# A change to a kernel

A Trainium2 kernel in raw Bass. Each change is traced through the code before it is run; then its result is given, and at the end why.

## The inputs

From the reference program:

~~~python
D_MODEL = 1024
BATCH = 1
SEQ = 512
DEPTH = 1
DEC_BATCH = 8
DEC_SEQ = 1
PAST_LEN = 256
PAGE_SIZE = 128
MIX_W = D_MODEL
GROUP_W = MIX_W // 4
POOL_W = GROUP_W
POOL_WINDOWS = (2, 4, 8, 16)
POOL_GROUP = POOL_W // len(POOL_WINDOWS)
POOL_KEEP = max(POOL_WINDOWS) - 1
RG_W = GROUP_W
RG_HEADS = 4
RG_BLOCK = RG_W // RG_HEADS
RG_CONV = 4
RG_C = 8.0
HEAD_DIM = 64
N_HEADS = GROUP_W // HEAD_DIM
N_KV = 2
GQA = N_HEADS // N_KV
CMP_BLOCK = 32
CMP_STRIDE = 16
SEL_BLOCK = 64
SEL_TOPK = 16
WINDOW = 512
Q_BLOCK = 128
SC_W = GROUP_W
SC_CONV = 3
N_GROUPS = 4
EXP_PER_GROUP = 8
N_EXPERTS = N_GROUPS * EXP_PER_GROUP
TOP_E = 2
D_EXPERT = 512
MOE_BLOCK = 128
EPS = 1e-6
SPLIT_SIZES = (POOL_W, RG_W, RG_W, N_HEADS * HEAD_DIM, 6 * N_KV * HEAD_DIM, 3 * N_HEADS, 3 * SC_W)
N_IN = sum(SPLIT_SIZES)
kernel_name = 'hymba_pool_rglru_nsa_shortconv_hmoe_step'
~~~

The reference program's inputs, by name, type and shape:

~~~text
x_prompt: float32 [1, 512, 1024]
x_sample: float32 [8, 1, 1024]
cache_nsa: float32 [1, 20, 128, 4, 2, 64]
state_win_kv: float32 [1, 8, 256, 2, 2, 64]
state_pool: float32 [1, 8, 15, 256]
state_rg_conv: float32 [1, 8, 3, 256]
state_rg_h: float32 [1, 8, 256]
state_sc_conv: float32 [1, 8, 2, 256]
page_table: int32 [8, 2]
norm_mix_g: float32 [1, 1024]
w_in: float32 [1, 1024, 2572]
pool_w: float32 [1, 4, 64, 64]
pool_scale: float32 [1, 256]
rg_conv_w: float32 [1, 4, 256]
rg_conv_b: float32 [1, 256]
rg_w_a: float32 [1, 4, 64, 64]
rg_b_a: float32 [1, 256]
rg_w_x: float32 [1, 4, 64, 64]
rg_b_x: float32 [1, 256]
rg_lambda: float32 [1, 256]
nsa_phi: float32 [1, 2, 2048, 64]
nsa_phi_b: float32 [1, 2, 64]
nsa_qk_g: float32 [1, 4, 64]
sc_conv_w: float32 [1, 3, 256]
sc_conv_b: float32 [1, 256]
mix_out_g: float32 [1, 1024]
w_out: float32 [1, 1024, 1024]
norm_ffn_g: float32 [1, 1024]
router_group_w: float32 [1, 1024, 4]
router_group_b: float32 [1, 4]
router_expert_w: float32 [1, 1024, 32]
router_expert_b: float32 [1, 32]
exp_w_gu: float32 [1, 32, 1024, 1024]
exp_w_down: float32 [1, 32, 512, 1024]
~~~

## The kernel

This version passes the check below. Parts that the changes do not touch are left out, as marked.

~~~python
import concourse.bass as bass
from concourse import mybir
from contextlib import ExitStack
F32 = mybir.dt.float32
BF16 = mybir.dt.bfloat16
I32 = mybir.dt.int32
U32 = mybir.dt.uint32
ALU = mybir.AluOpType
ACT = mybir.ActivationFunctionType
X_AXIS = mybir.AxisListType.X
D = 1024
SEQ = 512
NS = 8
T = SEQ + NS
HALF = T // 2
PAST = 256
PAGE = 128
GW = 256
HD = 64
NTILE = 5
KC = D // 128
POOL_KEEP = 15
RG_KEEP = 3
SC_KEEP = 2
N_CMP_P = SEQ // 16
N_CMP_S = PAST // 16
N_CHUNK = N_CMP_P + NS * N_CMP_S
# ... lines 28 to 31 left out
GU_PARTS = 4
ROUNDS = -(-T // CAP)
EPS = 1e-6
# ... lines 35 to 38 left out
W_SLOTS = 4
W_LAST = 256 + 12
NORM_STEP = 8
N_PAIR = 16
TILES = [4, 0, 1, 2, 3]
PROJ_TILES = [0, 4, 1, 2, 3]
PAGE_BUFS = 4
SAMPLES_AT = {1: (0,), 2: (1, 2), 3: (3, 4, 5), "end": (6, 7)}
ROWS = [128] * 4 + [NS]
COL = [0, 128, 256, 384, SEQ]
P_POOL_SCALE, P_CONV_W, P_CONV_B, P_BA, P_BX, P_LAM = 0, 2, 10, 12, 14, 16
P_SC_W, P_SC_B, P_OUT_G, P_PHI_B, P_QG, P_KCG, P_FFN_G, P_ROWS = 18, 24, 26, 34, 36, 37, 38, 46
def psum_jobs():
    jobs, turn = [], [0]
    def take(name, bank=None):
        if bank is None:
            bank = turn[0] % 6
            turn[0] += 1
        jobs.append((name, bank))
    def feature(g, halves=(0, 1)):
# ... lines 59 to 68 stand in the diff
        if i < 4:
            take(f"B{i}")
# ... lines 71 to 74 left out
        if last is not None:
            take(f"K{last}")
            if last < 4:
                take(f"R{last}")
        for b in SAMPLES_AT.get(i, ()):
# ... lines 80 to 85 stand in the diff
        take(f"sR{b}")
# ... lines 87 to 94 stand in the diff
    take("VT")
# ... lines 96 to 99 left out
    feature("R")
    take("PT")
# ... lines 102 to 107 stand in the diff
        take(n)
# ... lines 109 to 119 left out
        for kv in range(2):
# ... lines 121 to 125 left out
        for kv in range(2):
# ... lines 127 to 155 left out
def layer_kernel(nc, a, o):
    jobs = psum_jobs()
    bank_of, turn_of, uses = {}, {}, [0] * 8
    for name, bank in jobs:
# ... lines 160 to 162 left out
    with ctx:
# ... lines 164 to 167 left out
        class Region:
            def __init__(self, name, floats):
                self.t, self.n, self.at = sb(name, [128, floats]), floats, 0
            def cut(self, floats, pattern=None, **dims):
                assert self.at + floats <= self.n, (self.at, floats, self.n)
                v = self.t[:, self.at:self.at + floats]
                self.at += floats
                return v.rearrange(pattern, **dims) if pattern else v
            def rewind(self, at=0):
                self.at = at
        reg_a = Region("reg_a", 12288)
        reg_b = Region("reg_b", 12288)
        reg_x = Region("reg_x", 5120)
        reg_h = Region("reg_h", 5120)
# ... lines 182 to 188 stand in the diff
        xn = reg_h.cut(5120, "p (t d) -> p t d", t=5)
        xnT = reg_b.cut(8 * T, "p (c t) -> p c t", c=8)
# ... lines 191 to 193 left out
        rows = reg_h.cut(2560, "p (t f) -> p t f", t=5)
        win = reg_h.cut(1280, "p (t f) -> p t f", t=5)
# ... lines 196 to 209 stand in the diff
        vw_cache = reg_a.cut(2048, "p (b g f) -> p b g f", b=NS, g=2)
        smp_kT = [reg_a.cut(514, "p (r t) -> p r t", r=2) for _ in range(2)]
        reg_b.at = 6208
        q_masked = reg_b.cut(NS * 32)
        p_masked = reg_b.cut(4 * NS * 32)
        smp_p = reg_b.cut(2 * 257, "p (r t) -> p r t", r=2)
        smp_pc = reg_b.cut(16)
        smp_pc3 = reg_b.cut(128, "p (b c) -> p b c", b=NS)
        smp_pcT = reg_b.cut(32)
        smp_diag = reg_b.cut(64, "p (r t) -> p r t", r=2)
        smp_new = reg_b.cut(64, "p (r t) -> p r t", r=2)
        smp_o = reg_b.cut(64)
        smp_o2 = reg_b.cut(64)
# ... lines 223 to 228 stand in the diff
        cmp_s = reg_b.cut(512, "p (u c) -> p u c", u=16)
        page_k += [reg_b.cut(768, "p (g f) -> p g f", g=2) for _ in range(PAGE_BUFS // 2)]
        win_k += [reg_b.cut(256, "p (g f) -> p g f", g=2) for _ in range(PAGE_BUFS // 2)]
        reg_x.rewind()
        u_ext = reg_x.cut(2 * (POOL_KEEP + SEQ), "p (j t) -> p j t", j=2)
        r_ext = reg_x.cut(2 * (RG_KEEP + SEQ), "p (j t) -> p j t", j=2)
        c_ext = reg_x.cut(2 * (SC_KEEP + SEQ), "p (j t) -> p j t", j=2)
        u_smp = reg_x.cut(16, "p (j t) -> p j t", j=2)
        r_smp = reg_x.cut(16, "p (j t) -> p j t", j=2)
# ... lines 238 to 271 left out
        scale = reg_h.cut(20)
# ... lines 273 to 291 left out
        ident = small.cut(128)
        ones = small.cut(128)
# ... lines 294 to 304 left out
        params = small.cut(P_ROWS)
# ... lines 306 to 312 left out
        kv_of_row = small.cut(2)
# ... lines 314 to 316 left out
        rt_w = small.cut(KC * 36, "p (c e) -> p c e", c=KC)
        rt_b = small.cut(36)
# ... lines 319 to 324 stand in the diff
        hrs = small.cut(40, "p (t h) -> p t h", t=5)
        gates = small.cut(60, "p (t h) -> p t h", t=5)
# ... lines 327 to 329 left out
        smx = small.cut(3)
        ssum = small.cut(3)
# ... lines 332 to 352 left out
        bank = [ctx.enter_context(nc.psum_tensor(f"bank{i}", [128, 512], F32)) for i in range(8)]
# ... lines 354 to 356 left out
        bank_read = [sem(f"bank_read{i}") for i in range(8)]
# ... lines 358 to 373 stand in the diff
        smp_loaded = [sem(f"smp_loaded{i}") for i in range(PAGE_BUFS)]
# ... lines 375 to 377 left out
        down_loaded = [[sem(f"down_loaded{i}_{half}") for half in range(2)] for i in range(3)]
        x_gathered = [sem(f"x_gathered{i}") for i in range(2)]
        y_scattered = [sem(f"y_scattered{i}") for i in range(2)]
        def claim(eng, job):
            if turn_of[job]:
                eng.wait_ge(bank_read[bank_of[job]], turn_of[job])
            return bank[bank_of[job]]
        def filled(ins, job):
            ins.then_inc(bank_full[bank_of[job]], 1)
        def taken(eng, job):
            eng.wait_ge(bank_full[bank_of[job]], turn_of[job] + 1)
            return bank[bank_of[job]]
        def copied(ins, job):
            ins.then_inc(bank_read[bank_of[job]], 1)
        def drained(eng, job):
            eng.wait_ge(bank_read[bank_of[job]], turn_of[job] + 1)
# ... lines 394 to 400 left out
            def link(ins):
                count[0] += 1
                ins.then_inc(S[s], 1)
                eng.wait_ge(S[s], count[0])
# ... lines 405 to 417 left out
        @block.sync
# ... lines 419 to 425 stand in the diff
                width = W_LAST if n == W_SLOTS - 1 else 256
                eng.dma_start(w_last if n == W_SLOTS - 1 else w_slot[n], w_in[:, :, off:off + width]).then_inc(w_loaded[n], 16)
            eng.dma_start(par_rows[P_POOL_SCALE:P_POOL_SCALE + 2, :], a["pool_scale"].rearrange("l (j p) -> (l j) p", p=128)).then_inc(S["par_loaded"], 16)
            eng.dma_start(par_rows[P_CONV_W:P_CONV_W + 8, :], a["rg_conv_w"].rearrange("l k (j p) -> (l k j) p", p=128)).then_inc(S["par_loaded"], 16)
# ... lines 430 to 434 left out
            for half in range(2):
                lo = 64 * half
                eng.dma_start(par_rows[P_PHI_B:P_PHI_B + 2, lo:lo + 64], a["nsa_phi_b"].rearrange("l c d -> (l c) d")).then_inc(S["par_loaded"], 16)
# ... lines 438 to 441 left out
            eng.dma_start(st_pool[:, :], a["state_pool"].rearrange("l b k c -> (l b k) c")).then_inc(S["states_loaded"], 16)
# ... lines 443 to 452 stand in the diff
                eng.dma_start(pool_w[lo:lo + 64, j, lo:lo + 64], a["pool_w"][0, k]).then_inc(S["blocks_loaded"], 16)
# ... lines 454 to 456 left out
            for b in range(NS):
                k = b % PAGE_BUFS
                if b >= PAGE_BUFS:
                    eng.wait_ge(bank_full[bank_of[f"sK{b - PAGE_BUFS}"]], turn_of[f"sK{b - PAGE_BUFS}"] + 1)
# ... lines 461 to 468 stand in the diff
            readers = ["A3", "A3", "B3", "C3", "FU11", "FX11"]
# ... lines 470 to 476 left out
            eng.dma_start(rt_b[:, 0:4], a["router_group_b"].rearrange("l d -> (l d)").partition_broadcast(128)).then_inc(S["rtw_loaded"], 16)
# ... lines 478 to 484 stand in the diff
            eng.dma_start(o["rows_p"].rearrange("l b (t p) c k d -> p (l b t) (c k d)", p=128), rows[:, 0:4, :]).then_inc(S["rows_stored"], 16)
            eng.dma_start(o["rows_s"].rearrange("l b t c k d -> (l b t) (c k d)"), rows[0:NS, 4, :]).then_inc(S["rows_stored"], 16)
            eng.dma_start(o["win_p"].rearrange("l b (t p) c k d -> p (l b t) (c k d)", p=128), win[:, 0:4, :]).then_inc(S["rows_stored"], 16)
            eng.dma_start(o["win_s"].rearrange("l b t c k d -> (l b) t (c k d)")[:, PAST - 1, :], win[0:NS, 4, :]).then_inc(S["rows_stored"], 16)
            eng.wait_ge(bank_full[bank_of["FB11"]], turn_of["FB11"] + 1)
            for half in range(2):
                src = a["w_out"].rearrange("l (c p) n -> p (l c) n", p=128)[:, :, 512 * half:512 * half + 512]
# ... lines 492 to 543 left out
            eng.sem_inc(S["outputs_done"], 1)
# ... lines 545 to 548 left out
        def _(eng):
# ... lines 550 to 562 left out
            eng.sem_inc(S["blocks_zeroed"], 1)
# ... lines 564 to 655 left out
# ... lines 656 to 668 stand in the diff
                    if e:
                        eng.wait_ge(y_scattered[(e - 1) % 2], 16 * N_EXP * r + 32 * ((e + 1) // 2))
                        eng.sem_inc(S["scatter_asked"], 1)
                    add_rows(e)
                for b in range(2):
                    eng.wait_ge(y_scattered[b], 16 * N_EXP * (r + 1))
                    eng.sem_inc(S["scatter_asked"], 1)
                eng.sem_inc(S["round_scattered"], 1)
        @block.scalar
# ... lines 678 to 691 stand in the diff
                    eng.wait_ge(bank_full[bank_of["xTb3"]], turn_of["xTb3"] + 1)
# ... lines 693 to 698 stand in the diff
                    copy(rows[0:NS, 4, 256:512], ps[64:64 + NS, 0:256])
# ... lines 700 to 712 stand in the diff
                if i == 4:
                    eng.wait_ge(S["params_made"], 1)
                v = ps[:, 0:4 * r].rearrange("p (g t) -> p g t", g=4)
                eng.activation(qT[:, :, c:c + r], v[:, 0:2, :], ACT.Copy, scale=qg_scaled)
# ... lines 717 to 726 stand in the diff
                    drained(eng, "K4")
                copy(smp_kT[b % 2][:, :, 256:257], kT[:, :, SEQ + b:SEQ + b + 1])
# ... lines 729 to 743 left out
            eng.activation(gates[:, 0:4, :], gates[:, 0:4, :], ACT.Tanh, scale=0.5)
            eng.activation(gates[0:NS, 4, :], gates[0:NS, 4, :], ACT.Tanh, scale=0.5).then_inc(S["gates_tanh"], 1)
# ... lines 746 to 756 stand in the diff
# ... lines 757 to 776 left out
            eng.sem_inc(S["f_copied"], 1)
            for r in range(3):
# ... lines 779 to 785 stand in the diff
            eng.wait_ge(S["cmp_max"], 1)
            eng.activation(cmp_s, cmp_s, ACT.Exp).then_inc(S["cmp_exp"], 1)
# ... lines 788 to 947 left out
        def _(eng):
            def mm(out, lhsT, rhs, start, stop):
                return eng.matmul(out, lhsT, rhs, start=start, stop=stop, skip_group_check=True)
# ... lines 951 to 968 stand in the diff
# ... lines 969 to 972 left out
            def project(i):
                for name, slots in (("A", (0, 1)), ("B", (2,)), ("C", (3,))):
                    ps = claim(eng, f"{name}{i}")
                    for k, w in enumerate(slots):
# ... lines 977 to 979 left out
                        width = weights.shape[2]
# ... lines 981 to 983 left out
            def turn_qk(n):
# ... lines 985 to 993 left out
                if i < 4:
                    ps = claim(eng, f"R{i}")
                    turn(ps[:, 0:128], rows[:, i, 0:128])
                    filled(turn(ps[:, 128:256], rows[:, i, 128:256]), f"R{i}")
            def sample_scores(b):
# ... lines 999 to 1005 stand in the diff
                    filled(ins, "SW")
                else:
                    ins.then_inc(S["sample_scores"], 1)
            def sample_keys(b):
# ... lines 1010 to 1017 stand in the diff
                    turn(ps[:, 128 * g:128 * g + 128], page_k[b % PAGE_BUFS][:, g, 256:384])
# ... lines 1019 to 1025 left out
            for n, i in enumerate(PROJ_TILES):
# ... lines 1027 to 1042 left out
                if n:
# ... lines 1044 to 1049 stand in the diff
            sample_scores(NS - 1)
# ... lines 1051 to 1064 stand in the diff
                for j in halves_of:
                    halves = [claim(eng, f"F{g}{j}{h}") for h in range(2)]
                    for c in range(KC):
                        w = w_slot[n % W_SLOTS][:, c, 128 * j:128 * j + 128]
                        for h in range(2):
# ... lines 1070 to 1075 stand in the diff
            features("X")
# ... lines 1077 to 1084 left out
            ps2 = [claim(eng, f"cp{kv}") for kv in range(2)]
# ... lines 1086 to 1101 left out
            filled(mm(claim(eng, "pn")[0:NS, 0:64], row_of_sample[0:32, :], smp_diag[0:32].rearrange("p r t -> p (r t)"), True, True), "pn")
            drained(eng, "PT")
# ... lines 1104 to 1118 stand in the diff
            ps = claim(eng, "RGs")
# ... lines 1120 to 1282 left out
            def slot_table(made):
# ... lines 1284 to 1286 left out
                ins.then_inc(S["table_made"], 1)
            def gate_table():
                eng.wait_ge(S["gates_made"], 1)
                for m_ in range(10):
                    ins = mm(bank[0][:, 64:256], in_slot[:, m_ // 2, m_ % 2, :], scale_ids[:, m_ // 2, m_ % 2].rearrange("p f e -> p (f e)"), m_ == 0, m_ == 9)
# ... lines 1292 to 1298 stand in the diff
                ins.then_inc(S["xe_turned"], 1)
# ... lines 1300 to 1341 left out
        @block.vector
# ... lines 1343 to 1360 stand in the diff
                drained(eng, "params")
# ... lines 1362 to 1388 left out
                eng.sem_inc(S["params_made"], 1)
            eng.wait_ge(S["kg_loaded"], 16)
            for n, i in enumerate(PROJ_TILES):
# ... lines 1392 to 1412 left out
                if n == 2:
                    drained(eng, "K4")
                    for kv in range(2):
                        lo = 64 * kv
                        for g in range(2):
                            first = 2 * kv + g
# ... lines 1419 to 1436 stand in the diff
            link(eng.reciprocal(kc_sq, kc_sq))
            link(stt(kcT, kcT, params[:, P_KCG:P_KCG + 1], kc_sq, ALU.mult, ALU.mult))
            eng.tensor_copy(kc_a[:, 0:128].rearrange("p (h c) -> p h c", h=4), vcT[:, 0:32].unsqueeze(1).to_broadcast([128, 4, 32])).then_inc(S["kc_made"], 1)
# ... lines 1440 to 1445 left out
            copied(ins, "VT")
# ... lines 1447 to 1453 stand in the diff
                for i in range(4):
# ... lines 1455 to 1486 left out
            tt(cmp_s, cmp_s, cmp_w.unsqueeze(2).to_broadcast([128, 16, 32]), ALU.mult).then_inc(S["cmp_scaled"], 1)
            eng.memset(u_ext[:, :, 0:POOL_KEEP], 0.0)
# ... lines 1489 to 1505 stand in the diff
            for k, win_len in enumerate((2, 4, 8, 16)):
                lo, j = 64 * (k % 2), k // 2
# ... lines 1508 to 1523 stand in the diff
                taps = keep + 1
                w = [params[:, w_at + 2 * k + j:w_at + 2 * k + j + 1] for k in range(taps)]
                bias = params[:, b_at + j:b_at + j + 1]
                old = st_misc[j][:, old_at:old_at + NS * keep].rearrange("p (b k) -> p b k", k=keep)
                ts(out[:, j, 0:SEQ], ext[:, j, 0:SEQ], w[0], bias, ALU.mult, ALU.add)
                link(ts(out[:, j, SEQ:T], old[:, :, 0], w[0], bias, ALU.mult, ALU.add))
                for k in range(1, taps):
# ... lines 1531 to 1536 stand in the diff
# ... lines 1537 to 1541 left out
# ... lines 1542 to 1550 stand in the diff
# ... lines 1551 to 1754 left out
                eng.tensor_copy(slot_no, row).then_inc(S["idx_steps"], 1)
                eng.wait_ge(S["idx_steps"], steps + 1)
                stt(slot_v[:, 0], tile, 128.0, slot_no, ALU.mult, ALU.add).then_inc(S["idx_steps"], 1)
# ... lines 1758 to 1777 left out
            eng.sem_inc(S["idx_made"], 1)
# ... lines 1779 to 1798 left out
            eng.sem_inc(S["round_open"], 1)
# ... lines 1800 to 1813 left out
                eng.tensor_reduce(slot_scale, bank[0][:, 64:256].rearrange("p (x f e) -> p x e f", x=2, f=3), X_AXIS, ALU.add).then_inc(S["slot_gates_made"], 1)
# ... lines 1815 to 1824 left out
                eng.tensor_copy(row_of, row_next).then_inc(S["idx_made"], 1)
                eng.sem_inc(S["round_open"], 1)
# ... lines 1827 to 1839 left out
    arrays, ins, outs = {}, {}, {}
# ... lines 1841 to 1843 left out
        ins[name] = nc.dram_tensor(f"in_{name}", arr.shape, mybir.dt.from_np(arr.dtype), kind="ExternalInput").ap()
# ... lines 1845 to 1849 left out
~~~

## The check

Each version is built for the chip and then run in the instruction-level simulator with its race detector on. The run must end, and the outputs must be finite and agree with the reference within bounds. A version can fail by a data race, a semaphore race, a deadlock, NaN or inf, wrong values, a read of memory that it has not written, or a refusal by the build. The simulator fills memory that was never written with NaN and refuses most reads of bytes that still belong to an earlier tile. The race detector takes semaphore waits and drains, with what follows from them, as order. Queue order serves between TensorE's matmuls and transposes, except in the row-tile case below; on another engine it does not order a compute instruction's write after an earlier compute instruction's read, whatever the distance. It also counts as data races, when nothing orders them, two engines on one PSUM bank and 32-partition quadrant, reads included; two matmuls from different row tiles of one tiling mode into one bank and quadrant; and two Pool instructions in which different Q7 cores both read or both write the same 16 partitions, the cores being counted from each operand's start partition. A wait on an engine's compute instruction covers its earlier compute instructions. Most reads of SBUF or PSUM bytes last written under another tensor's name are refused, padding included.

## Change 1, to the kernel above

~~~diff
--- before.py
+++ after.py
@@ -59,10 +59,11 @@
         for j in halves:
             take(f"F{g}{j}0")
             take(f"F{g}{j}1")
-    take("xT4")
+    take("gain")
     for i in range(4):
         take(f"xTa{i}")
         take(f"xTb{i}")
+    take("xT4")
     last = None
     for i in PROJ_TILES:
         take(f"A{i}")
@@ -80,6 +81,7 @@
             take(f"sR{b}")
             take(f"sK{b}")
         last = i
+    take("RS")
     take("K3")
     take("R3")
     for b in SAMPLES_AT["end"]:
@@ -87,8 +89,8 @@
         take(f"sK{b}")
     take("SS", 6)
     take("SW", 7)
-    for n in ("CK0", "CK1", "CV0", "CV1"):
-        take(n)
+    take("CK")
+    take("CV")
     feature("U")
     take("CN")
     feature("X")
@@ -102,6 +104,7 @@
     take("pn")
     take("SO")
     feature("Z")
+    take("SOs")
     feature("C", [0])
     take("RGs")
     for n in ("RA0", "RX0", "RA1", "RX1"):
@@ -182,7 +185,7 @@
         reg_y = Region("reg_y", 4352)
         reg_w = Region("reg_w", 8288)
         reg_q = Region("reg_q", 2080)
-        small = Region("small", 2399)
+        small = Region("small", 2407)
         gu_w = [r.t[:, 0:8192].rearrange("p (c n) -> p c n", c=8) for r in (reg_a, reg_b, reg_w)]
         down_w = [r.t[:, at:at + 4096].rearrange("p (s c n) -> p s c n", s=2, c=2) for r, at in ((reg_a, 8192), (reg_b, 8192), (reg_h, 0))]
         x_in = reg_x.cut(5120, "p (t d) -> p t d", t=5)
@@ -196,14 +199,16 @@
         ynsa = reg_h.cut(1280, "p (t f) -> p t f", t=5)
         qT = reg_q.cut(2 * T, "p (g t) -> p g t", g=2)
         kT = reg_q.cut(2 * T, "p (r t) -> p r t", r=2)
-        raw = reg_x.t[:, :].rearrange("p (c t) -> p c t", c=2)
-        gain_mix = reg_y.cut(D)
+        raw = reg_x.t[:, :].rearrange("p (c k t) -> p c k t", c=2, k=2)
+        gain_rows = reg_y.cut(128)[0:KC]
+        root_diag = reg_y.cut(512, "p (t n) -> p t n", t=4)
         par_rows = reg_y.cut(128)[0:P_ROWS]
         st_rows = reg_y.cut(GW)[0:48]
         st_pool = reg_y.cut(GW)[0:120]
         qn_buf = [reg_b.t[:, 4160 + 512 * k:4672 + 512 * k] for k in range(2)]
         sq_buf = [reg_b.t[:, 5184 + 512 * k:5696 + 512 * k] for k in range(2)]
-        phi = reg_a.cut(4096, "p (c j h n) -> p c j h n", c=2, j=16, h=2)
+        phi = reg_a.cut(2048, "p (c j h n) -> p c j h n", c=2, j=8, h=2)
+        reg_a.at = 4096
         page_k = [reg_a.cut(768, "p (g f) -> p g f", g=2) for _ in range(PAGE_BUFS // 2)]
         win_k = [reg_a.cut(256, "p (g f) -> p g f", g=2) for _ in range(PAGE_BUFS // 2)]
         vs_cache = reg_a.cut(2048, "p (b g f) -> p b g f", b=NS, g=2)
@@ -223,6 +228,7 @@
         kc_a = reg_b.cut(N_CHUNK)
         kcT = reg_b.cut(N_CHUNK)
         kc_sq = reg_b.cut(N_CHUNK)
+        smp_part, part_sel = kc_sq[:, 0:128], kc_sq[:, 128:160]
         vcT = reg_b.cut(N_CHUNK)
         vc_smp = reg_b.cut(128)
         vc_blk = reg_b.cut(256)
@@ -319,6 +325,7 @@
         kg = small.cut(128, "p (r d) -> p r d", r=2)
         sumsq = small.cut(8)
         x1_sq = small.cut(10, "p (t h) -> p t h", t=5)
+        gain_col = small.cut(KC)
         gain_x = small.cut(8, "p (s c) -> p s c", s=2)
         rstd = small.cut(8)
         hss = small.cut(40, "p (t h) -> p t h", t=5)
@@ -358,16 +365,16 @@
         names = """par_loaded gain_loaded gainf_loaded states_loaded blocks_loaded phi_loaded pages_loaded
             kg_loaded wout_loaded rtw_loaded
             vcache_loaded consts_made vector_chain pool_chain
-            xsq_done rstd_asked rstd_made xn_made hss_made hrs_made qk_normed gates_tanh gates_raw
-            rows_stored states_stored params_made sp_exp_asked sp_exp sample_scores q_masked_made
+            xsq_done rstd_asked rstd_made xn_made root_spread hss_made hrs_made qk_normed gates_tanh gates_raw
+            rows_stored states_stored params_made sp_exp_asked sp_exp sample_scores q_masked_made smp_parts
             kc_copied kc_sum kc_made smax_made sp_scaled smp_o_made smp_o_moved
             u_copied pool_pad pool_d f_copied conv_made rg_t2 rg_sqrt h_made sc_z sc_b
             att_max att_pv cmp_max cmp_exp cmp_scaled yn_made yn_ss yn_rs yn_scaled sq_made nrm_made tails_made
             tails_stored x1_ss x1_asked x1_rs rtw_scaled x_reloaded yT_ready routed kc_squared yn_sq
             rt_d rt_exp mask_made rounds_made
             xe_turned xe_made gu_done silu_done hid_made xt_turned hT_made down_done y_copied
-            ffn_in_stored in_slot_made table_made idx_steps idx_made next_at scatter_asked gather_asked round_scattered round_open
-            gates_made gates_tabled xe_arrived slot_gates_made x1_stored outputs_done ident_made blocks_zeroed x1_smp""".split()
+            ffn_in_stored in_slot_made table_made idx_steps idx_made next_at scatter_asked round_scattered round_open
+            gates_made gates_tabled slot_gates_made x1_stored outputs_done ident_made blocks_zeroed x1_smp""".split()
         S = {n: sem(n) for n in names}
         x_loaded = [sem(f"x_loaded{i}") for i in range(NTILE)]
         w_loaded = [sem(f"w_loaded{i}") for i in range(W_SLOTS)]
@@ -419,7 +426,7 @@
         def _(sp_eng):
             eng = sp_eng
             eng.dma_start(x_in[0:NS, 4, :], xs_dram).then_inc(x_loaded[4], 16)
-            eng.dma_start(gain_mix, a["norm_mix_g"].rearrange("l d -> (l d)").partition_broadcast(128)).then_inc(S["gain_loaded"], 16)
+            eng.dma_start(gain_rows, a["norm_mix_g"].rearrange("l (c p) -> (l c) p", p=128)).then_inc(S["gain_loaded"], 16)
             for i in range(4):
                 eng.dma_start(x_in[:, i, :], x_dram[:, i, :]).then_inc(x_loaded[i], 16)
             for n, off in enumerate(W_CHUNKS[:W_SLOTS]):
@@ -443,10 +450,10 @@
             eng.dma_start(kg[:, :, :], a["nsa_qk_g"].rearrange("l r d -> (l r) d")[2:4].partition_broadcast(128)).then_inc(S["kg_loaded"], 16)
             eng.dma_start(pages[:, :], a["page_table"].rearrange("b n -> (b n)").unsqueeze(0)).then_inc(S["pages_loaded"], 16)
             for c in range(2):
-                for kv in range(2):
+                for odd in range(2):
                     for half in range(2):
-                        src = a["nsa_phi"].rearrange("l c (h j d) n -> d (l c h) j n", h=2, d=HD)[:, 2 * c + half]
-                        eng.dma_start(phi[64 * kv:64 * kv + 64, c, :, kv ^ half, :], src).then_inc(S["phi_loaded"], 16)
+                        src = a["nsa_phi"][0, c].rearrange("(h j o d) n -> h o d j n", h=2, o=2, d=HD)[half, odd]
+                        eng.dma_start(phi[64 * odd:64 * odd + 64, c, :, half, :], src).then_inc(S["phi_loaded"], 16)
             eng.wait_ge(S["blocks_zeroed"], 1)
             for k in range(4):
                 lo, j = 64 * (k % 2), k // 2
@@ -461,8 +468,9 @@
                 for g in range(2):
                     page = eng.value_load(pages[0:1, 2 * b + g:2 * b + g + 1], min_val=0, max_val=cache.shape[0] // PAGE - 1)
                     rows_of_page = cache[bass.ds(page * PAGE, PAGE)]
-                    eng.dma_start(page_k[k][:, g, :], rows_of_page[:, 0:384]).then_inc(smp_loaded[k], 16)
-                    eng.dma_start(vs_cache[:, b, g, :], rows_of_page[:, 384:512]).then_inc(S["vcache_loaded"], 16)
+                    pairs = rows_of_page.rearrange("(m o) f -> m o f", o=2)
+                    eng.dma_start(page_k[k][64 * g:64 * g + 64, :, :], pairs[:, :, 0:384]).then_inc(smp_loaded[k], 16)
+                    eng.dma_start(vs_cache[64 * g:64 * g + 64, b, :, :], pairs[:, :, 384:512]).then_inc(S["vcache_loaded"], 16)
                 eng.dma_start(win_k[k][:, :, :], win_state[b].rearrange("(g p) f -> p g f", p=128)[:, :, 0:128]).then_inc(smp_loaded[k], 16)
             eng.dma_start(vw_cache[:, :, 0, :], win_state[:, 0:128, 128:256].rearrange("b p f -> p b f")).then_inc(S["vcache_loaded"], 16)
             eng.dma_start(vw_cache[:, :, 1, :], win_state[:, 128:256, 128:256].rearrange("b p f -> p b f")).then_inc(S["vcache_loaded"], 16)
@@ -478,7 +486,7 @@
             eng.dma_start(rt_b[:, 4:36], a["router_expert_b"].rearrange("l d -> (l d)").partition_broadcast(128)).then_inc(S["rtw_loaded"], 16)
             for s in range(2):
                 eng.dma_start(gain_x[:, s, :], a["norm_ffn_g"].rearrange("l (s p c) -> p (l s) c", s=2, c=4)[:, s]).then_inc(S["gainf_loaded"], 16)
-            eng.wait_ge(S["smp_o_made"], 1)
+            eng.wait_ge(S["smp_o_made"], 2)
             for h in range(4):
                 eng.dma_start(ynsa[0:NS, 4, HD * h:HD * h + HD], smp_o2[h:32:4, :]).then_inc(S["smp_o_moved"], 16)
             eng.wait_ge(S["qk_normed"], NTILE)
@@ -656,13 +664,13 @@
             with eng.Fori(0, rounds) as r:
                 n = N_EXP * r
                 eng.wait_ge(S["idx_made"], r + 1)
-                eng.sem_inc(S["gather_asked"], 1)
+                eng.sem_inc(S["scatter_asked"], 1)
                 gather(0)
                 gather(1)
                 for e in range(N_EXP):
                     if e + 2 < N_EXP:
                         eng.wait_ge(S["xe_turned"], n + e + 1)
-                        eng.sem_inc(S["gather_asked"], 1)
+                        eng.sem_inc(S["scatter_asked"], 1)
                         gather(e + 2)
                     eng.wait_ge(S["y_copied"], n + e + 3)
                     eng.sem_inc(S["scatter_asked"], 1)
@@ -678,14 +686,17 @@
         def _(eng):
             def copy(out, in_):
                 return eng.activation(out, in_, ACT.Copy)
-            for i in TILES:
+            def square_tile(i):
                 eng.wait_ge(x_loaded[i], 16)
                 eng.activation(xn[0:ROWS[i], i, :], x_in[0:ROWS[i], i, :], ACT.Square, accum_out=sumsq[0:ROWS[i], i:i + 1]).then_inc(S["xsq_done"], 1)
-            ps = taken(eng, "xT4")
-            copied(copy(xnT[:, :, SEQ:T], ps[:, 0:64].rearrange("p (c t) -> p c t", c=8)), "xT4")
+            square_tile(4)
+            drained(eng, "gain")
             for i in range(4):
                 ps = taken(eng, f"xTa{i}")
-                copied(copy(xnT[:, 0:4, COL[i]:COL[i] + 128], ps[:, :].rearrange("p (c t) -> p c t", c=4)), f"xTa{i}")
+                for c in range(4):
+                    ins = eng.activation(xnT[:, c, COL[i]:COL[i] + 128], ps[:, 128 * c:128 * c + 128], ACT.Copy, scale=gain_col[:, c:c + 1])
+                copied(ins, f"xTa{i}")
+                square_tile(i)
             def kv_rows(n, i):
                 r = ROWS[i]
                 if n == 0:
@@ -693,6 +704,8 @@
                 if n >= 2:
                     eng.wait_ge(bank_full[bank_of[f"K{PROJ_TILES[n - 2]}"]], turn_of[f"K{PROJ_TILES[n - 2]}"] + 1)
                 ps = taken(eng, f"A{i}")
+                eng.wait_ge(S["rstd_made"], NTILE)
+                root = rstd[0:r, i:i + 1]
                 if i == 4:
                     copy(qn_buf[n % 2][0:NS, 0:256], ps[0:NS, 0:256])
                     copy(rows[0:NS, 4, 0:256], ps[32:32 + NS, 0:256])
@@ -700,13 +713,13 @@
                     copy(gates[0:NS, 4, :], ps[96:96 + NS, 256:W_LAST])
                     copied(copy(win[0:NS, 4, :], ps[96:96 + NS, 0:256]), "A4")
                     return
-                copy(qn_buf[n % 2][0:r, 0:256], ps[0:r, 0:256])
-                copied(copy(rows[0:r, i, 0:256], ps[0:r, 256:512]), f"A{i}")
+                eng.activation(qn_buf[n % 2][0:r, 0:256], ps[0:r, 0:256], ACT.Copy, scale=root)
+                copied(eng.activation(rows[0:r, i, 0:256], ps[0:r, 256:512], ACT.Copy, scale=root), f"A{i}")
                 ps = taken(eng, f"B{i}")
-                copied(copy(rows[0:r, i, 256:512], ps[0:r, 0:256]), f"B{i}")
+                copied(eng.activation(rows[0:r, i, 256:512], ps[0:r, 0:256], ACT.Copy, scale=root), f"B{i}")
                 ps = taken(eng, f"C{i}")
-                copy(gates[0:r, i, :], ps[0:r, 256:W_LAST])
-                copied(copy(win[0:r, i, :], ps[0:r, 0:256]), f"C{i}")
+                eng.activation(gates[0:r, i, :], ps[0:r, 256:W_LAST], ACT.Copy, scale=root)
+                copied(eng.activation(win[0:r, i, :], ps[0:r, 0:256], ACT.Copy, scale=root), f"C{i}")
             def feature_qk(i):
                 r, c = ROWS[i], COL[i]
                 ps = taken(eng, f"K{i}")
@@ -717,10 +730,15 @@
                 copied(copy(kT[:, :, c:c + r], v[:, 2:4, :]), f"K{i}")
                 if i < 4:
                     ps = taken(eng, f"R{i}")
-                    copied(copy(raw[:, :, c:c + r], ps[:, 0:256].rearrange("p (g t) -> p g t", g=2)), f"R{i}")
+                    for kv in range(2):
+                        by_pair = ps[64 * kv:64 * kv + 64, 0:256].rearrange("p (c t o) -> p c t o", c=2, o=2)
+                        for odd in range(2):
+                            ins = copy(raw[64 * odd:64 * odd + 64, :, kv, c // 2:c // 2 + 64], by_pair[:, :, :, odd])
+                    copied(ins, f"R{i}")
             def sample_keys(b):
                 ps = taken(eng, f"sR{b}")
-                copied(copy(raw[:, :, SEQ + PAST * b:SEQ + PAST * (b + 1)], ps[:, :].rearrange("p (c t) -> p c t", c=2)), f"sR{b}")
+                first = (SEQ + PAST * b) // 2
+                copied(copy(raw[:, :, :, first:first + 128], ps[:, :].rearrange("p (c k t) -> p c k t", c=2, k=2)), f"sR{b}")
                 if b >= 2:
                     eng.wait_ge(S["sample_scores"], b - 1)
                 if b == 0:
@@ -746,11 +764,12 @@
             for b in SAMPLES_AT["end"]:
                 sample_keys(b)
             for comp, (name, out) in enumerate((("CK", kc_a), ("CV", vcT))):
+                ps = taken(eng, name)
                 for kv in range(2):
                     lo = 64 * kv
                     other = 64 - lo
-                    ps = taken(eng, f"{name}{kv}")
-                    eng.activation(out[lo:lo + 64, 0:N_CHUNK - 1], ps[other:other + 64, 1:N_CHUNK], ACT.Identity, bias=params[lo:lo + 64, P_PHI_B + comp:P_PHI_B + comp + 1]).then_inc(S["kc_copied"], 1)
+                    first = N_CHUNK * kv + 1 - kv
+                    eng.activation(out[lo:lo + 64, 0:N_CHUNK - 1], ps[other:other + 64, first:first + N_CHUNK - 1], ACT.Identity, bias=params[lo:lo + 64, P_PHI_B + comp:P_PHI_B + comp + 1]).then_inc(S["kc_copied"], 1)
             eng.wait_ge(S["kc_sum"], 1)
             eng.activation(kc_sq, kcT, ACT.Square).then_inc(S["kc_squared"], 1)
             def features(g, out_p, out_s, pad, func=ACT.Copy):
@@ -779,7 +798,7 @@
                 eng.wait_ge(S["smax_made"], r + 1)
                 if r < 2:
                     ps = taken(eng, "SSSW"[2 * r:2 * r + 2])
-                    copied(eng.activation(smp_p[0:32, r, :], ps[0:32, 0:257], ACT.Exp, bias=smx[0:32, r:r + 1], accum_out=ssum[0:32, r:r + 1]), "SSSW"[2 * r:2 * r + 2])
+                    copied(eng.activation(smp_p[0:32, r, :], ps[32 * r:32 * r + 32, 0:257], ACT.Exp, bias=smx[0:32, r:r + 1], accum_out=ssum[0:32, r:r + 1]), "SSSW"[2 * r:2 * r + 2])
                 else:
                     ps = taken(eng, "cs")
                     copied(eng.activation(smp_pc[0:32, 0:15], ps[0:32, 0:15], ACT.Exp, bias=smx[0:32, 2:3], accum_out=ssum[0:32, 2:3]), "cs")
@@ -951,18 +970,20 @@
             def turn(out, in_):
                 return eng.transpose(out, in_, ident[0:in_.shape[0], 0:in_.shape[0]])
             eng.wait_ge(S["ident_made"], 1)
+            eng.wait_ge(S["gain_loaded"], 16)
+            filled(turn(claim(eng, "gain")[:, 0:KC], gain_rows), "gain")
+            for i in range(4):
+                eng.wait_ge(x_loaded[i], 16)
+                for k, name in enumerate(("xTa", "xTb")):
+                    ps = claim(eng, f"{name}{i}")
+                    for c in range(4):
+                        ins = turn(ps[:, 128 * c:128 * c + 128], x_in[:, i, 512 * k + 128 * c:512 * k + 128 * c + 128])
+                    filled(ins, f"{name}{i}")
             eng.wait_ge(S["xn_made"], 1)
             ps = claim(eng, "xT4")
             for c in range(KC):
                 ins = turn(ps[:, 8 * c:8 * c + 8], xn[0:NS, 4, 128 * c:128 * c + 128])
             filled(ins, "xT4")
-            for i in range(4):
-                eng.wait_ge(S["xn_made"], i + 2)
-                for k, name in enumerate(("xTa", "xTb")):
-                    ps = claim(eng, f"{name}{i}")
-                    for c in range(4):
-                        ins = turn(ps[:, 128 * c:128 * c + 128], xn[:, i, 512 * k + 128 * c:512 * k + 128 * c + 128])
-                    filled(ins, f"{name}{i}")
             def project_samples():
                 ps = claim(eng, "A4")
                 for c in range(KC):
@@ -999,7 +1020,7 @@
                 drained(eng, f"sK{b}")
                 for r, name in enumerate(("SS", "SW")):
                     ps = claim(eng, name) if b == 0 else bank[bank_of[name]]
-                    ins = mm(ps[0:32, 0:257], q_masked[:, 32 * b:32 * b + 32], smp_kT[b % 2][:, r, :], b == 0, b == NS - 1)
+                    ins = mm(ps[32 * r:32 * r + 32, 0:257], q_masked[:, 32 * b:32 * b + 32], smp_kT[b % 2][:, r, :], b == 0, b == NS - 1)
                     if b == NS - 1 and name == "SS":
                         filled(ins, name)
                 if b == NS - 1:
@@ -1010,8 +1031,10 @@
                 eng.wait_ge(smp_loaded[b % PAGE_BUFS], 48 * (b // PAGE_BUFS + 1))
                 ps = claim(eng, f"sR{b}")
                 for c in range(2):
-                    for g in range(2):
-                        ins = turn(ps[:, 256 * c + 128 * g:256 * c + 128 * g + 128], page_k[b % PAGE_BUFS][:, g, 128 * c:128 * c + 128])
+                    for kv in range(2):
+                        at = 128 * c + 64 * kv
+                        for odd in range(2):
+                            ins = mm(ps[64 * odd:64 * odd + 64, 2 * at:2 * at + 128], page_k[b % PAGE_BUFS][:, odd, at:at + 64], ident, True, True)
                 filled(ins, f"sR{b}")
                 ps = claim(eng, f"sK{b}")
                 for g in range(2):
@@ -1044,6 +1067,11 @@
                     turn_qk(n - 1)
                 for b in SAMPLES_AT.get(i, ()):
                     sample_keys(b)
+            eng.wait_ge(S["root_spread"], 1)
+            ps = claim(eng, "RS")
+            for i in range(4):
+                ins = mm(ps[:, 128 * i:128 * i + 128], ones, root_diag[:, i, :], True, True)
+            filled(ins, "RS")
             turn_qk(4)
             for b in SAMPLES_AT["end"]:
                 sample_keys(b)
@@ -1051,14 +1079,11 @@
             eng.wait_ge(S["phi_loaded"], 16 * 8)
             drained(eng, f"sR{NS - 1}")
             for comp, name in enumerate(("CK", "CV")):
-                ps2 = [claim(eng, f"{name}{kv}") for kv in range(2)]
-                for j in range(16):
-                    for kv in range(2):
-                        lo = 64 * kv
-                        src = raw[lo:lo + 64, comp, :].rearrange("p (n s) -> p n s", s=16)[:, :, j]
-                        ins = mm(ps2[kv][:, 0:N_CHUNK], phi[lo:lo + 64, comp, j].rearrange("p h n -> p (h n)"), src, j == 0, j == 15)
-                        if j == 15:
-                            filled(ins, f"{name}{kv}")
+                ps = claim(eng, name)
+                for j in range(8):
+                    src = raw[:, comp].rearrange("p k (n s) -> p k n s", s=8)[:, :, :, j]
+                    ins = mm(ps[:, 0:2 * N_CHUNK].rearrange("p (k n) -> p k n", k=2), phi[:, comp, j].rearrange("p h n -> p (h n)"), src, j == 0, j == 7)
+                filled(ins, name)
             def features(g, halves_of=(0, 1)):
                 n = 4 + "UXRZCB".index(g)
                 eng.wait_ge(w_loaded[n % W_SLOTS], 16 * (n // W_SLOTS + 1))
@@ -1070,6 +1095,7 @@
                             ins = mm(halves[h][:, 0:HALF], w, xnT[:, c, HALF * h:HALF * (h + 1)], c == 0, c == KC - 1)
                             if c == KC - 1:
                                 filled(ins, f"F{g}{j}{h}")
+            drained(eng, "RS")
             features("U")
             eng.wait_ge(S["kc_squared"], 1)
             filled(mm(claim(eng, "CN")[:, 0:N_CHUNK], block_ones, kc_sq, True, True), "CN")
@@ -1104,15 +1130,18 @@
             drained(eng, "pn")
             eng.wait_ge(S["vcache_loaded"], 16 * (2 * NS + 2))
             ps = claim(eng, "SO")
-            for r, v in enumerate((vs_cache, vw_cache)):
-                for g in range(2):
-                    for b in range(NS):
-                        at = 32 * NS * (2 * r + g) + 32 * b
-                        mm(ps[0:32, 0:128], p_masked[:, at:at + 32], v[:, b, g, :], r == 0 and g == 0 and b == 0, False)
-            mm(ps[0:32, 0:128], smp_new[0:NS, 0, :], rows[0:NS, 4, 384:512], False, False)
-            mm(ps[0:32, 0:128], smp_new[0:NS, 1, :], win[0:NS, 4, 128:256], False, False)
-            filled(mm(ps[0:32, 0:128], smp_pcT, vc_smp, False, True), "SO")
+            for b in range(NS):
+                for r, v in enumerate((vs_cache, vw_cache)):
+                    for g in range(2):
+                        q = 2 * r + g
+                        at = 32 * NS * q + 32 * b
+                        mm(ps[32 * q:32 * q + 32, 0:128], p_masked[:, at:at + 32], v[:, b, g, :], b == 0, q == 3 and b == NS - 1)
+            mm(ps[0:32, 0:128], smp_new[0:NS, 0, :], rows[0:NS, 4, 384:512], False, True)
+            mm(ps[32:64, 0:128], smp_new[0:NS, 1, :], win[0:NS, 4, 128:256], False, True)
+            filled(mm(ps[64:96, 0:128], smp_pcT, vc_smp, False, True), "SO")
             features("Z")
+            eng.wait_ge(S["smp_parts"], 2)
+            filled(mm(claim(eng, "SOs")[0:32, 0:128], part_sel, smp_part, True, True), "SOs")
             features("C", [0])
             eng.wait_ge(S["conv_made"], 1)
             xc = m[1]
@@ -1292,7 +1321,7 @@
                 ins.then_inc(S["gates_tabled"], 1)
             def turn_tokens(b, gathered):
                 eng.wait_ge(x_gathered[b], gathered)
-                eng.sem_inc(S["xe_arrived"], 1)
+                eng.sem_inc(S["scatter_asked"], 1)
                 by_channel = xe_rows[b].rearrange("n (p c) -> n c p", c=4)
                 for c in range(4):
                     ins = turn(bank[1][:, 128 * c:128 * c + 128], by_channel[:, c, :])
@@ -1343,18 +1372,27 @@
         def _(eng):
             link = chain_of(eng, "vector_chain")
             tt, ts, stt = eng.tensor_tensor, eng.tensor_scalar, eng.scalar_tensor_tensor
-            eng.wait_ge(S["gain_loaded"], 16)
-            for n, i in enumerate(TILES):
-                r = ROWS[i]
+            def ask_root(n):
+                r = ROWS[TILES[n]]
                 eng.wait_ge(S["xsq_done"], n + 1)
-                ts(sumsq[0:r, i:i + 1], sumsq[0:r, i:i + 1], 1.0 / D, EPS, ALU.mult, ALU.add).then_inc(S["rstd_asked"], 1)
-            for n, i in enumerate(TILES):
-                r = ROWS[i]
-                eng.wait_ge(S["rstd_made"], n + 1)
-                stt(xn[0:r, i, :], x_in[0:r, i, :], rstd[0:r, i:i + 1], gain_mix[0:r, :], ALU.mult, ALU.mult).then_inc(S["xn_made"], 1)
+                ts(sumsq[0:r, TILES[n]:TILES[n] + 1], sumsq[0:r, TILES[n]:TILES[n] + 1], 1.0 / D, EPS, ALU.mult, ALU.add).then_inc(S["rstd_asked"], 1)
+            ps = taken(eng, "gain")
+            copied(eng.tensor_copy(gain_col, ps[:, 0:KC]), "gain")
+            ask_root(0)
+            drained(eng, "gain")
             for i in range(4):
                 ps = taken(eng, f"xTb{i}")
-                copied(eng.tensor_copy(xnT[:, 4:8, COL[i]:COL[i] + 128], ps[:, :].rearrange("p (c t) -> p c t", c=4)), f"xTb{i}")
+                copied(tt(xnT[:, 4:8, COL[i]:COL[i] + 128], ps[:, :].rearrange("p (c t) -> p c t", c=4), gain_col[:, 4:8].unsqueeze(2).to_broadcast([128, 4, 128]), ALU.mult), f"xTb{i}")
+                ask_root(i + 1)
+                if i == 1:
+                    eng.wait_ge(S["rstd_made"], 1)
+                    ts(xn[0:NS, 4, :], x_in[0:NS, 4, :], rstd[0:NS, 4:5], None, ALU.mult).then_inc(S["xn_made"], 1)
+            ps = taken(eng, "xT4")
+            copied(tt(xnT[:, :, SEQ:T], ps[:, 0:64].rearrange("p (c t) -> p c t", c=8), gain_col.unsqueeze(2).to_broadcast([128, KC, NS]), ALU.mult), "xT4")
+            eng.wait_ge(S["rstd_made"], NTILE)
+            for i in range(4):
+                ins = ts(root_diag[:, i, :], ident, rstd[:, i:i + 1], None, ALU.mult)
+            ins.then_inc(S["root_spread"], 1)
             def parameters():
                 ps = taken(eng, "params")
                 copied(eng.tensor_copy(params, ps[:, 0:P_ROWS]), "params")
@@ -1419,18 +1457,21 @@
                             dst = q_masked[lo:lo + 64, first:first + 36 * (NS - 1) + 1:36]
                             ins = eng.tensor_copy(dst, qT[lo:lo + 64, g, SEQ:T])
                     ins.then_inc(S["q_masked_made"], 1)
+            ps = taken(eng, "RS")
+            copied(tt(xnT[:, :, 0:SEQ], xnT[:, :, 0:SEQ], ps[:, :].unsqueeze(1).to_broadcast([128, KC, SEQ]), ALU.mult), "RS")
             eng.wait_ge(S["gates_tanh"], 1)
             ts(gates[0:NS, 4, :], gates[0:NS, 4, :], 0.5, 0.5, ALU.mult, ALU.add)
             ts(gates[:, 0:4, :], gates[:, 0:4, :], 0.5, 0.5, ALU.mult, ALU.add).then_inc(S["gates_raw"], 1)
             eng.memset(kcT[:, N_CHUNK - 1:N_CHUNK], 0.0)
             eng.memset(vcT[:, N_CHUNK - 1:N_CHUNK], 0.0)
             for comp, (name, first, out) in enumerate((("CK", kc_a, kcT), ("CV", vcT, vcT))):
+                eng.wait_ge(S["kc_copied"], 2 * comp + 2)
+                ps = taken(eng, name)
                 for kv in range(2):
-                    lo = 64 * kv
-                    eng.wait_ge(S["kc_copied"], 2 * comp + kv + 1)
-                    ps = taken(eng, f"{name}{kv}")
-                    copied(tt(out[lo:lo + 64, 0:N_CHUNK - 1], first[lo:lo + 64, 0:N_CHUNK - 1], ps[lo:lo + 64, 0:N_CHUNK - 1], ALU.add), f"{name}{kv}")
-                    drained(eng, f"{name}{kv}")
+                    lo, at = 64 * kv, (N_CHUNK + 1) * kv
+                    ins = tt(out[lo:lo + 64, 0:N_CHUNK - 1], first[lo:lo + 64, 0:N_CHUNK - 1], ps[lo:lo + 64, at:at + N_CHUNK - 1], ALU.add)
+                copied(ins, name)
+                drained(eng, name)
                 if comp == 0:
                     eng.sem_inc(S["kc_sum"], 1)
             drained(eng, "CN")
@@ -1447,7 +1488,8 @@
             for r, name in enumerate(("SS", "SW", "cs")):
                 ps = taken(eng, name)
                 width = 257 if r < 2 else 15
-                eng.tensor_reduce(smx[0:32, r:r + 1], ps[0:32, 0:width], X_AXIS, ALU.max, negate=True).then_inc(S["smax_made"], 1)
+                lo = 32 if name == "SW" else 0
+                eng.tensor_reduce(smx[0:32, r:r + 1], ps[lo:lo + 32, 0:width], X_AXIS, ALU.max, negate=True).then_inc(S["smax_made"], 1)
             eng.memset(cmp_s[:, :, 31:32], NEG)
             for kv in range(2):
                 ps = taken(eng, f"cp{kv}")
@@ -1489,17 +1531,6 @@
             eng.memset(r_ext[:, :, 0:RG_KEEP], 0.0)
             link(eng.memset(c_ext[:, :, 0:SC_KEEP], 0.0))
             eng.sem_inc(S["u_copied"], 1)
-            ps = taken(eng, "PT")
-            for k in range(4):
-                dst = p_masked[:, 256 * k:256 * k + 256]
-                for h in range(4):
-                    eng.tensor_copy(dst[:, h:h + 36 * (NS - 1) + 1:36], ps[:, 32 * k + h:32 * k + 32:4])
-            copied(eng.tensor_copy(smp_pcT, ps[:, 128:160]), "PT")
-            ps = taken(eng, "SO")
-            link(ts(smp_o[0:32, :], ps[0:32, 0:64], kv_of_row[0:32, 0:1], None, ALU.mult))
-            copied(stt(smp_o2[0:32, :], ps[0:32, 64:128], kv_of_row[0:32, 1:2], smp_o[0:32, :], ALU.mult, ALU.add), "SO")
-            drained(eng, "SO")
-            eng.sem_inc(S["smp_o_made"], 1)
             d = m[3]
             eng.wait_ge(S["u_copied"], 2)
             drained(eng, "states")
@@ -1508,16 +1539,12 @@
                 link(eng.tensor_reduce(d[lo:lo + 64, j, SEQ:T], st_poolT[j][lo:lo + 64, :, POOL_KEEP - win_len + 1:POOL_KEEP], X_AXIS, ALU.add))
                 link(tt(d[lo:lo + 64, j, SEQ:T], d[lo:lo + 64, j, SEQ:T], u_smp[lo:lo + 64, j, :], ALU.add))
                 link(ts(d[lo:lo + 64, j, SEQ:T], d[lo:lo + 64, j, SEQ:T], inv_win[lo:lo + 64, j:j + 1], None, ALU.mult))
-            E = POOL_KEEP + SEQ
-            s2, s4, s8 = m[0], m[6], m[2]
-            link(eng.tensor_tensor(s2[:, 1, 0:SEQ], u_ext[:, 1, 15:E], u_ext[:, 1, 14:E - 1], ALU.add))
-            link(eng.tensor_copy(s4[:, 1, 0:2], s2[:, 1, 0:2]))
-            link(eng.tensor_tensor(s4[:, 1, 2:SEQ], s2[:, 1, 2:SEQ], s2[:, 1, 0:SEQ - 2], ALU.add))
-            link(eng.tensor_copy(s8[:, 1, 0:4], s4[:, 1, 0:4]))
-            link(eng.tensor_tensor(s8[:, 1, 4:SEQ], s4[:, 1, 4:SEQ], s4[:, 1, 0:SEQ - 4], ALU.add))
-            link(eng.tensor_copy(d[64:128, 1, 0:8], s8[64:128, 1, 0:8]))
-            link(eng.tensor_tensor(d[64:128, 1, 8:SEQ], s8[64:128, 1, 8:SEQ], s8[64:128, 1, 0:SEQ - 8], ALU.add))
-            eng.sem_inc(S["pool_pad"], 1)
+            ps = taken(eng, "PT")
+            for k in range(4):
+                dst = p_masked[:, 256 * k:256 * k + 256]
+                for h in range(4):
+                    eng.tensor_copy(dst[:, h:h + 36 * (NS - 1) + 1:36], ps[:, 32 * k + h:32 * k + 32:4])
+            copied(eng.tensor_copy(smp_pcT, ps[:, 128:160]), "PT")
             eng.wait_ge(S["f_copied"], 1)
             xc, u, a_, sq = m[1], m[4], m[2], m[0]
             def conv(j, out, ext, new, keep, w_at, b_at, old_at):
@@ -1531,6 +1558,25 @@
                     stt(out[:, j, 0:SEQ], ext[:, j, k:k + SEQ], w[k], out[:, j, 0:SEQ], ALU.mult, ALU.add)
                     src = old[:, :, k] if k < keep else new[:, j, :]
                     link(stt(out[:, j, SEQ:T], src, w[k], out[:, j, SEQ:T], ALU.mult, ALU.add))
+            for j in range(2):
+                conv(j, xc, r_ext, r_smp, RG_KEEP, P_CONV_W, P_CONV_B, 0)
+            eng.sem_inc(S["conv_made"], 1)
+            ps = taken(eng, "SO")
+            copied(eng.tensor_copy(smp_part, ps[:, 0:128]), "SO")
+            drained(eng, "SO")
+            eng.sem_inc(S["smp_o_made"], 1)
+            eng.sem_inc(S["smp_parts"], 1)
+            eng.tensor_reduce(part_sel, ident.rearrange("p (q c) -> p c q", q=4), X_AXIS, ALU.add).then_inc(S["smp_parts"], 1)
+            E = POOL_KEEP + SEQ
+            s2, s4, s8 = m[0], m[6], m[2]
+            link(eng.tensor_tensor(s2[:, 1, 0:SEQ], u_ext[:, 1, 15:E], u_ext[:, 1, 14:E - 1], ALU.add))
+            link(eng.tensor_copy(s4[:, 1, 0:2], s2[:, 1, 0:2]))
+            link(eng.tensor_tensor(s4[:, 1, 2:SEQ], s2[:, 1, 2:SEQ], s2[:, 1, 0:SEQ - 2], ALU.add))
+            link(eng.tensor_copy(s8[:, 1, 0:4], s4[:, 1, 0:4]))
+            link(eng.tensor_tensor(s8[:, 1, 4:SEQ], s4[:, 1, 4:SEQ], s4[:, 1, 0:SEQ - 4], ALU.add))
+            link(eng.tensor_copy(d[64:128, 1, 0:8], s8[64:128, 1, 0:8]))
+            link(eng.tensor_tensor(d[64:128, 1, 8:SEQ], s8[64:128, 1, 8:SEQ], s8[64:128, 1, 0:SEQ - 8], ALU.add))
+            eng.sem_inc(S["pool_pad"], 1)
             def short_conv(j):
                 ps = taken(eng, f"FC{j}0")
                 copied(tt(c_ext[:, j, SC_KEEP:SC_KEEP + HALF], z_buf[:, j, 0:HALF], ps[:, 0:HALF], ALU.mult), f"FC{j}0")
@@ -1542,9 +1588,11 @@
                 if j == 1:
                     eng.sem_inc(S["sc_z"], 1)
                 conv(j, z_buf, c_ext, c_smp, SC_KEEP, P_SC_W, P_SC_B, 24)
-            for j in range(2):
-                conv(j, xc, r_ext, r_smp, RG_KEEP, P_CONV_W, P_CONV_B, 0)
-            eng.sem_inc(S["conv_made"], 1)
+            ps = taken(eng, "SOs")
+            link(ts(smp_o[0:32, :], ps[0:32, 0:64], kv_of_row[0:32, 0:1], None, ALU.mult))
+            copied(stt(smp_o2[0:32, :], ps[0:32, 64:128], kv_of_row[0:32, 1:2], smp_o[0:32, :], ALU.mult, ALU.add), "SOs")
+            drained(eng, "SOs")
+            eng.sem_inc(S["smp_o_made"], 1)
             eng.wait_ge(S["f_copied"], 2)
             short_conv(0)
             ti = m[5]
~~~

### Trace

1. Hunks, in order.
 - Jobs: `gain` is first, `xT4` moves behind `xTb3`, `RS` comes before `K3`, CK0/CK1/CV0/CV1 become CK and CV, and `SOs` follows Z.
 - Storage: small grows by 8 floats. `raw` becomes (c k t). reg_y holds `gain_rows` and `root_diag`. `phi` is halved. `smp_part` and `part_sel` sit in `kc_sq`. `gain_col` is new.
 - Semaphores: `root_spread` and `smp_parts` are added; `gather_asked` and `xe_arrived` fold into `scatter_asked`.
 - Sync: gain, phi and page layouts change, and `smp_o_made` is awaited at 2.
 - Scalar: squares interleave with xTa copies; evacuations scale by gain or root; raw copies, the CK/CV bias reads and the SW rows change.
 - Tensor: raw x is turned; SW goes to rows 32-63; sR uses matmuls against `ident`; RS, 8-step CK/CV, four-quadrant SO and SOs.
 - Vector: the norm start, RS multiply, CK sums, and the order d samples, PT, conv, SO, pool chain, SOs.

2. Opening banks. gain=0, xTa0=1, xTb0=2, xTa1=3, xTb1=4, xTa2=5, xTb2=0, xTa3=1, xTb3=2, xT4=3, A0=4. The PE issues in that order. xTb2 waits for one read of bank 0, given by `copied(eng.tensor_copy(gain_col...), "gain")`. xT4 needs the xTa1 read. Is there a cycle through `xn_made`? Vector makes it at i==1 after `rstd_made` 1. That follows `ask_root(0)`, which needs only `square_tile(4)`, the first scalar work. `ask_root(i+1)` needs xsq_done i+2, supplied by `square_tile(i)` behind an xTa copy. No link points back.

3. Does scalar read `gain_col` early? `drained(eng, "gain")` stands before its first scaled copy, and vector has the same drain. `gain_rows` is [8,128], and its turn gives [128,8] against `ident[0:8,0:8]`, so `gain_col[p,c]` is the gain of channel 128c+p, as xnT stores it.

4. Overlays. `raw` lies over `x_in`; scalar both reads x_in in squares and writes raw later, and queue order is not enough. The path is xsq_done, the five `ask_root` calls, rstd_asked, then `eng.wait_ge(S["rstd_made"], NTILE)` in `kv_rows`, ahead of every raw copy. The producer of `rstd_made` is left out. Vector's read of x_in tile 4 precedes xn_made, xT4 and A0, which scalar awaits. `rows` over the square scratch in xn is ordered by the same waits.

5. Projection uses unnormalised prompt rows, and A, B and C evacuations multiply by `rstd[0:r, i]`. Tile 4 was already normalised, so its early return does not scale. Features need normalised xnT: `ones` times the diagonal gives rstd[n] on every partition, and vector multiplies in place. Could project(3) still be reading xnT? RS is issued after the loop, and vector takes RS; the Trainium skill states that matmuls complete in program order. PE then runs `drained(eng, "RS")` before U. RS at bank r is reused by sK7; vector reaches RS after tile work that needs only earlier fills, so no deadlock.

6. `raw` has 5120/4 = 1280 pairs = (512+2048)/2. For a sample, page_k[64g+m, o] is token 2m+o of page g. The matmul writes row 64·odd+d, column 256c+128kv+n; the copy reads (c k t) with 2·2·128 = 512. R copies take 64 pairs at c//2 from stride 2. First pair for b=7: (512+1792)/2 = 1152, ending at 1280. Phi row (half, 2j+odd, d) meets raw pair 8n+j, token 16n+2j+odd.

7. The CK output is rows half·64, columns 160kv+n, 320 floats. Scalar for kv=0 takes rows 64-127 from column 1 (second half, chunk n+1); for kv=1 rows 0-63 from 160. Vector takes rows 0-63 from 0, then rows 64-127 from 161 to 319. Each pair is first half n plus second half n+1. Do both engines touch the bank together? Vector waits `kc_copied` 2, then 4, before reading.

8. sK now yields keys in (parity, pair) order. vs_cache[64g+m, b, o] has the same order as PT's chunk o, so each probability meets its own value row. Softmax does not depend on order. Counts: 48 per slot, and 16·18 for vcache, unchanged.

9. SW in rows 32-63: matmul, max and exp all use rows 32-63, with outputs at 0-31. The passing code already shifts partitions on scalar, bias included. SO: each quadrant q gets start at b==0, and the skill says the clear covers only the written quadrants, so four open groups in one bank do not clear each other. Tails go to quadrants 0, 1 and 2 without start. `part_sel[p,c]` is 1 where p%32==c, so SOs sums the quadrants. `kc_sq` was last read by PE in CN and by vector's linked stt, both earlier; 128+32 = 160 columns.

10. Vector reordering. PT now waits behind `u_copied` 2 and `states`. The scalar signalling for u_copied is left out. `f_copied` 1 precedes the sample exps on which PT rests, so PT already implies it. SO waits behind conv, but PE only needs conv after C[0]. SOs needs `smp_parts` 2, made before any SOs read. `smp_o_made` 1 still means SO is finished; the DMA waits for 2.

11. Suspicion: `conv_made` now precedes the pool chain, which uses `s2=m[0]`, `s8=m[2]`, the same tiles as sq and a_. Can gate work overwrite them early? The chain touches only `[:, 1, 0:SEQ]`. Banks after SOs=s: FC00 s+1, FC01 s+2, RGs s+3, RA0 s+4, RX0 s+5, RA1 = s. RA1's claim needs the SOs read, which vector does after the chain. If RA0/RX0 feed j=0 and RGs the sample columns, nothing overlaps; those writers are left out. Pool's own half was already concurrent with gate work.

12. A second overlay question: d samples (m[3]) and conv (m[1]) are now written before SO has read p_masked and the value caches. The cuts for `m` are left out. m[6], m[0] and m[2] in the chain stay behind SO, but whether m[1] or m[3] shares those bytes is not printed.

13. `scatter_asked` is incremented by Pool and PE; no printed line waits on it, so no wait can be met wrongly. Two names leave and two enter, so the semaphore total is level.

14. Weighing. Layout algebra, counts and banks all close. The riskiest new access is the pool chain on m[0] and m[2] after `conv_made`, held by RA1's claim of the SOs bank. The remaining risk is the unseen placement of m. The forecast is a pass; the alternative would be a data race.

Verdict before the run: it passes the check (chance of passing: 73 in 100).

### Result

The version passed the check. It also gave the right result on a Trainium2 chip.

## Why change 1 passed

A near version failed with a data race:

~~~text
PsumBankConflict: PSUM bank conflict (core 0): DVE READ(bank3) and the earlier Activation READ(bank3) both use PSUM bank 3, partitions 0-31, and nothing orders them: the earlier instruction is Activation instruction #102 and engine DVE is only synchronized with Activation instructions through #101.
Prior Instruction I-1814 : ACT Activation out=[dt.float32@reg_b_set+794866:[[12288, 64], [1, 159]]] in=[dt.float32@bank3_set+160:[[512, 64], [1, 159]], dt.float32@small_set+155026:[[2407, 64], [1, 1]], 1, 0] func=ActivationFunctionType.Identity  update:S[kc_copied]++1
[cut]
~~~

From that version to this one:

~~~diff
--- before.py
+++ after.py
@@ -1466,8 +1466,8 @@
             eng.memset(vcT[:, N_CHUNK - 1:N_CHUNK], 0.0)
             for comp, (name, first, out) in enumerate((("CK", kc_a, kcT), ("CV", vcT, vcT))):
+                eng.wait_ge(S["kc_copied"], 2 * comp + 2)
                 ps = taken(eng, name)
                 for kv in range(2):
                     lo, at = 64 * kv, (N_CHUNK + 1) * kv
-                    eng.wait_ge(S["kc_copied"], 2 * comp + kv + 1)
                     ins = tt(out[lo:lo + 64, 0:N_CHUNK - 1], first[lo:lo + 64, 0:N_CHUNK - 1], ps[lo:lo + 64, at:at + N_CHUNK - 1], ALU.add)
                 copied(ins, name)
~~~

The place where the near version broke is the merged compression output. Before the change, kv 0 and 1 had their own jobs, `CK0` and `CK1`, with consecutive turns and so different banks. Vector could add kv=0 after one `kc_copied` increment, while Scalar still read the other bank. Now both halves lie in one bank: kv 0 in columns 0-159, kv 1 in 160-319.

Scalar reads rows 64-127 from column 1, then rows 0-63 from column 160. Vector's first `tt` reads rows 0-63 from column 0. Different columns do not help: the message's rule is one bank and the same partitions, reads included, and the Trainium skill's PSUM page says the same, with VectorE-read against ScalarE-read measured.

`eng.wait_ge(S["kc_copied"], 2 * comp + 2)`, before the kv loop, keeps both Scalar reads ahead of both Vector reads. The near version waited `2 * comp + kv + 1`, which for kv=0 covers only Scalar's first read. Its message shows that: the prior read is `bank3_set+160`, 64 partitions of 159 columns, the kv=1 read; Vector is synchronized only through #101, and that read is #102. Its output offset 794866 is 64·12288 + 8434, and the printed cuts of `reg_b` put `kc_a` at 8434, so the job is CK. The part of the message shown does not print the Vector instruction, but of Vector's two reads of that job only the kv=0 `tt` reads partitions 0-31.

The trace in hindsight. The forecast was right. Step 7 decided it: it gave Scalar's kv=1 read as rows 0-63 from column 160, asked whether both engines touch the bank together, and closed that with the `kc_copied` waits of 2, then 4.



Step 14 ranked the pool chain on `m[0]` and `m[2]` as riskiest; the near version's fault lay in step 7's bank instead. Steps 4, 10, 11 and 12 rested partly on left-out lines: the producer of `rstd_made`, the signaller of `u_copied`, the gate writers and the cuts of `m`. Step 5's claim about Vector's earlier tile work, step 11's about Pool's own half and step 13's that no wait on `scatter_asked` can be met wrongly did too, unmarked. The pass settles these for the check, and the chip run gave the right result.

To carry over. To carry over in full: when two outputs that had separate PSUM banks are merged into one, recheck each semaphore count between two engines that read them: disjoint columns do not separate the reads, so a per-half wait must become a wait for every read of the other engine that shares a bank and quadrant, unless something else orders that read.
